# A change to a kernel

A Trainium2 kernel in raw Bass. Each change is traced through the code before it is run; then its result is given, and at the end why.

## The inputs

From the reference program:

~~~python
D_MODEL = 1024
BATCH = 1
SEQ = 256
DEPTH = 2
N_A_LAYERS = (DEPTH + 1) // 2
N_B_LAYERS = DEPTH // 2
N_DENSE = (DEPTH + 1) // 2
N_MOE = DEPTH // 2
MLA_HEADS = 8
QK_NOPE = 128
QK_ROPE = 64
V_HEAD = 128
Q_LORA = 384
KV_LORA = 256
ROPE_THETA = 10000.0
Q_BLOCK = 128
SWA_HEADS = 16
SWA_KV_HEADS = 2
SWA_HEAD_DIM = 64
WINDOW = 128
BLOCK = 128
REL_BUCKETS = 32
REL_MAX_DIST = 128
D_FF = 2816
N_EXPERTS = 8
TOP_K = 2
D_FF_EXPERT = 3584
EPS = 1e-6
NEG_INF = -1e30
kernel_name = "yoco_mla_swa_sink_t5_moe_trunk"
_drawn_inputs = setup_inputs
def setup_inputs(seed: int = 0) -> dict:
    key = jax.random.key(seed)
    ks = iter(jax.random.split(key, 40))
    f32 = jnp.float32
    def w(shape, fan_in):
        return jax.random.normal(next(ks), shape, f32) * (fan_in ** -0.5)
    def gain(shape):
        return 1.0 + 0.1 * jax.random.normal(next(ks), shape, f32)
    def small(shape, s=0.02):
        return s * jax.random.normal(next(ks), shape, f32)
    x = jax.random.normal(next(ks), (BATCH, SEQ, D_MODEL), f32)
    offset = jax.random.randint(next(ks), (BATCH, 1), 0, 1024, dtype=jnp.int32)
    positions = (offset + jnp.arange(SEQ, dtype=jnp.int32)[None, :]).astype(jnp.int32)
    kvw = SWA_KV_HEADS * SWA_HEAD_DIM
    return {
        "x": x,
        "positions": positions,
        "mla_w_in": w((N_A_LAYERS, D_MODEL, Q_LORA + KV_LORA + QK_ROPE), D_MODEL),
        "mla_g_q": gain((N_A_LAYERS, Q_LORA)),
        "mla_g_kv": gain((N_A_LAYERS, KV_LORA)),
        "mla_w_uq": w((N_A_LAYERS, Q_LORA, MLA_HEADS * (QK_NOPE + QK_ROPE)), Q_LORA),
        "mla_w_ukv": w((N_A_LAYERS, KV_LORA, MLA_HEADS * (QK_NOPE + V_HEAD)), KV_LORA),
        "mla_w_o": w((N_A_LAYERS, MLA_HEADS * V_HEAD, D_MODEL), MLA_HEADS * V_HEAD),
        "kv_g": gain((D_MODEL,)),
        "kv_w": w((D_MODEL, 2 * kvw), D_MODEL),
        "kv_b": small((2 * kvw,)),
        "swa_w_q": w((N_B_LAYERS, D_MODEL, SWA_HEADS * SWA_HEAD_DIM), D_MODEL),
        "swa_b_q": small((N_B_LAYERS, SWA_HEADS * SWA_HEAD_DIM)),
        "swa_sinks": small((N_B_LAYERS, SWA_HEADS), 0.5),
        "swa_w_o": w((N_B_LAYERS, SWA_HEADS * SWA_HEAD_DIM, D_MODEL), SWA_HEADS * SWA_HEAD_DIM),
        "swa_b_o": small((N_B_LAYERS, D_MODEL)),
        "rel_bias": small((REL_BUCKETS, SWA_HEADS), 0.5),
        "g_attn": gain((DEPTH, D_MODEL)),
        "g_ffn": gain((DEPTH, D_MODEL)),
        "ffn_w_gate": w((N_DENSE, D_MODEL, D_FF), D_MODEL),
        "ffn_w_up": w((N_DENSE, D_MODEL, D_FF), D_MODEL),
        "ffn_w_down": w((N_DENSE, D_FF, D_MODEL), D_FF),
        "moe_w_router": w((N_MOE, D_MODEL, N_EXPERTS), D_MODEL),
        "moe_w_gate": w((N_MOE, N_EXPERTS, D_MODEL, D_FF_EXPERT), D_MODEL),
        "moe_w_up": w((N_MOE, N_EXPERTS, D_MODEL, D_FF_EXPERT), D_MODEL),
        "moe_w_down": w((N_MOE, N_EXPERTS, D_FF_EXPERT, D_MODEL), D_FF_EXPERT),
        "g_final": gain((D_MODEL,)),
    }
def setup_inputs(seed=0):
    import zlib
    import numpy as np
    out = dict(_drawn_inputs(seed))
    spreads = {}
    factors = {'swa_b_q': 5.837, 'swa_sinks': 7.107}
    for name, (base, spread) in spreads.items():
        noise = np.random.default_rng([zlib.crc32(name.encode()), seed]).standard_normal(out[name].shape)
        drawn = base * np.exp(spread * noise) if base else spread * noise
        out[name] = __import__('jax').numpy.asarray(drawn.astype(out[name].dtype))
    for name, factor in factors.items():
        out[name] = (out[name] * factor).astype(out[name].dtype)
    return out
~~~

## The kernel

This version passes the check below. Parts that the changes do not touch are left out, as marked.

~~~python
from contextlib import ExitStack
import numpy as np
import concourse.bass as bass
from concourse import mybir
ALU = mybir.AluOpType
ACT = mybir.ActivationFunctionType
AX = mybir.AxisListType
F32 = mybir.dt.float32
F32R = mybir.dt.float32r
BF16 = mybir.dt.bfloat16
I32 = mybir.dt.int32
U32 = mybir.dt.uint32
P = 128
D = 1024
KD = D // P
S = 256
TT = S // P
EPS = 1e-6
NEG = -1e30
MH, NOPE, ROPE, VH = 8, 128, 64, 128
HALF = ROPE // 2
QL, KVL = 384, 256
MLA_SCALE = float((NOPE + ROPE) ** -0.5)
AH, KVH, HD = 16, 2, 64
G = AH // KVH
SWA_SCALE = float(HD ** -0.5)
WINDOW = 128
BUCKETS = 32
DFF = 2816
FC = 512
FCH = (DFF + FC - 1) // FC
NE, DFE = 8, 3584
HALF_F = DFE // 2
CH = HALF_F // 4
TILES = HALF_F // P
GROUPS = ((0, 5), (5, 10), (10, TILES))
SLOTS = 96
NARROW = 64
REST = SLOTS - NARROW
SWEEPS = -(-S // SLOTS)
ITEMS_MAX = NE * SWEEPS
# ... lines 42 to 50 stand in the diff
C_INV = C_THR + 1
C_MH = C_INV + HALF
C_N = C_MH + TT
V_GA0, V_GF0, V_GA1, V_KVG, V_GQ, V_GKV, V_KVB, V_BQ = 0, 8, 16, 24, 32, 35, 37, 38
V_N = V_BQ + G
MAGIC = 1.5 * 2.0 ** 23
TWO_PI = 2 * np.pi
C1 = float(np.float32(6.28125))
C2 = float(np.float32(np.round((TWO_PI - 6.28125) * 2 ** 20) / 2 ** 20))
C3 = float(np.float32(TWO_PI - 6.28125 - np.round((TWO_PI - 6.28125) * 2 ** 20) / 2 ** 20))
PI_LO = float(np.nextafter(np.float32(np.pi), np.float32(0)))
def constants():
    c = np.zeros((P, C_N), np.float32)
    r = np.arange(P)
    c[:, C_ID:C_ID + P] = np.eye(P)
    c[:, C_TRI:C_TRI + P] = r[:, None] < r[None, :]
    c[:, C_ONE:C_ONE + P] = 1.0
    causal = np.where(r[None, :] <= r[:, None], 0.0, NEG)
    c[:, C_MLA:C_MLA + P] = causal
    c[:, C_MLA + 2 * P:C_MLA + 3 * P] = causal
    c[:, C_WIN:C_WIN + P] = np.where(r[:, None] + P - r[None, :] < WINDOW, 0.0, NEG)
    c[:, C_WIN + P:C_WIN + 2 * P] = causal
    c[:, C_IOTA:C_IOTA + SLOTS] = np.arange(SLOTS)
    c[:, C_E8:C_E8 + NE] = np.arange(NE)
    exact = BUCKETS // 2
    log = [int(np.ceil(exact * 8.0 ** (j / 16) - 1e-9)) for j in range(1, BUCKETS - exact)]
    thr = [-1e9] + list(range(1, exact + 1)) + log
    c[:, C_THR] = np.tile(np.array(thr, np.float32), P // BUCKETS)
    c[:, C_INV:C_INV + HALF] = (10000.0 ** (-np.arange(HALF) / HALF)).astype(np.float32)
    c[:, C_MH:C_MH + TT] = -0.5
    return c
class Semaphores:
    def __init__(self, sem):
        self.consts_loaded = sem("consts_loaded")
        self.x_loaded0 = sem("x_loaded0")
        self.x_loaded1 = sem("x_loaded1")
        self.smalls_loaded = sem("smalls_loaded")
        self.biasrows_loaded = sem("biasrows_loaded")
        self.rel_loaded = sem("rel_loaded")
        self.out_stored = sem("out_stored")
        self.slot0 = sem("slot0")
        self.slot1 = sem("slot1")
        self.slot2 = sem("slot2")
        self.slot3 = sem("slot3")
        self.slot4 = sem("slot4")
        self.slot5 = sem("slot5")
        self.slot6 = sem("slot6")
        self.dve_chain = sem("dve_chain")
        self.act_chain = sem("act_chain")
        self.pool_chain = sem("pool_chain")
        self.vecT_mm = sem("vecT_mm")
        self.vecT_ready = sem("vecT_ready")
        self.ssq_ready = sem("ssq_ready")
        self.ms_ready = sem("ms_ready")
        self.rstd_ready = sem("rstd_ready")
# ... lines 106 to 148 left out
        self.fdown_mm = sem("fdown_mm")
# ... lines 150 to 180 left out
        self.piece_landed = [sem("piece_landed%d" % n) for n in range(LAPS)]
        self.ahead_loaded = sem("ahead_loaded")
        self.gu_read = sem("gu_read")
# ... lines 184 to 201 left out
def build(nc, x, positions, w_in, g_q, g_kv, w_uq, w_ukv, w_o, kv_g, kv_w, kv_b, swa_w_q, swa_b_q,
          swa_sinks, swa_w_o, swa_b_o, rel_bias, g_attn, g_ffn, f_gate, f_up, f_down, w_router,
          e_gate, e_up, e_down, g_final, consts, out):
    with ExitStack() as ctx:
# ... lines 206 to 215 left out
        ring = sb("ring", [P, RING, SLOT])
# ... lines 217 to 220 left out
        arena = sb("arena", [P, 12288])
# ... lines 222 to 240 left out
        used = [0]
        def carve(n, pattern=None, **dims):
            v = arena[:, used[0]:used[0] + n]
            used[0] += n
# ... lines 245 to 253 left out
        kr = carve(TT * P, "p (t n) -> p t n", t=TT)
        probs = carve(MH * 3 * P, "p (k n) -> p k n", k=MH)
        pT = carve(2 * 3 * P, "p (k n) -> p k n", k=2)
        cosn = carve(TT * 2 * HALF, "p (t n) -> p t n", t=TT)
        ang = carve(6 * TT * HALF, "p (a t n) -> p a t n", a=6, t=TT)
        rtmp = carve(2 * MH * HALF, "p (a n) -> p a n", a=2)
        mstat = carve(MH * 8, "p (k n) -> p k n", k=MH)
        QK_BANK = (2, 3, 6, 7, 6, 7, 6, 7)
        kT = xn[:].rearrange("p t n -> p (t n)").rearrange("p (k n) -> p k n", k=MH)
        v_rows = xT[:].rearrange("p k n -> p (k n)").rearrange("p (t n) -> p t n", t=TT)
        oT = xT2
        used[0] = 2 * 6 * S
        fhhT_hi = over("fhhT_hi", [P, 6, S], "arena", 0)
        fhhT_lo = over("fhhT_lo", [P, 6, S], "arena", 6 * S)
        xT_hi = over("xT_hi", [P, KD, S], "xT", 0)
        xT_lo = over("xT_lo", [P, KD, S], "xT2", 0)
        w_hi = over("w_hi", [P, 2, SLOT // 2], "ring", 5 * SLOT)
        w_lo = over("w_lo", [P, 2, SLOT // 2], "ring", 6 * SLOT)
        fhh = carve(2 * FC, "p (a n) -> p a n", a=2)
        fsg = carve(2 * FC, "p (a n) -> p a n", a=2)
        BIAS0 = used[0]
        bias0 = carve(AH * P, "p (k n) -> p k n", k=AH)
        bias1 = carve(AH * S, "p (k n) -> p k n", k=AH)
        onehot = sb("onehot", [P, 2, 3, P], BF16)
        assert used[0] <= 12288
        posq_i = sb("posq_i", [P, S], I32)
        posq = sb("posq", [P, S])
        posk_i = sb("posk_i", [P, 96], I32)
        posk = sb("posk", [P, 96])
        tabs_h = sb("tabs_h", [P, 2, 64])
        tabs = sb("tabs", [P, 64])
        tab_parts = sb("tab_parts", [P, 3, 64], BF16)
        used[0] = 0
        SCATTER_BANK = (6, 7, 6, 7)
        SWO_BANK = (5, 3, 0, 1)
        T_BANK = ((6, 7, 6), (0, 1, 2))
        GATHER_BANK, DOWN_BANK = 4, 6
        Q_BANK = (0, 5, 5, 5)
        sqT = carve(G * S, "p (k n) -> p k n", k=G)
        skT = carve(S)
        sv = carve(TT * P, "p (t n) -> p t n", t=TT)
        spT = carve(2 * 3 * P, "p (k n) -> p k n", k=2)
        grow = carve(D)
        assert used[0] <= BIAS0
        used[0] = BIAS0 + AH * 3 * P
        sstat = carve(8 * 2 * AH, "p (a b n) -> p a b n", a=8, b=2)
        soT = xT2
        bo_row = xn[:, 0, :]
        used[0] = 0
        sel = carve(TT * SLOTS, "p (t n) -> p t n", t=TT)
        selg = carve(TT * SLOTS, "p (t n) -> p t n", t=TT)
        sgt = carve(TT * P, "p (t n) -> p t n", t=TT)
        xgT = carve(KD * SLOTS, "p (k n) -> p k n", k=KD)
        hh = carve(HALF_F)
        sg = carve(2 * CH, "p (a n) -> p a n", a=2)
# ... lines 309 to 317 stand in the diff
        win, wuq, wukv, wo = (rows_of(w[0]) for w in (w_in, w_uq, w_ukv, w_o))
        fg, fu, fd = (rows_of(w[0]) for w in (f_gate, f_up, f_down))
        kvw, swq, swo = rows_of(kv_w), rows_of(swa_w_q[0]), rows_of(swa_w_o[0])
        stream = [
            ("win_q", win[:, :, 0:QL], KD, QL, s.latq_mm, 2),
            ("win_kv", win[:, :, QL:QL + KVL + ROPE], KD, KVL + ROPE, s.latkv_mm, 2),
            ("uq0", wuq[:, :, 0:768], 3, 768, s.qrope_mm, 2),
            ("uq1", wuq[:, :, 768:1536], 3, 768, s.qrope_mm, 4),
            ("ukv", wukv, 2, 2048, s.ukv_v_mm, 4),
            ("wo0", wo[:, :, 0:512], KD, 512, s.wo_mm, 4),
            ("wo1", wo[:, :, 512:1024], KD, 512, s.wo_mm, 4),
        ]
        def f_cols(c):
            return min(FC, DFF - c * FC)
        units = []
        for c in range(FCH):
            nk = SLOT // 2 // f_cols(c)
            for kind in "gu":
                units += [(kind, c, k0, nk, f_cols(c)) for k0 in range(0, KD, nk)]
            if c >= 1:
                units += [("d", c - 1, half, f_cols(c - 1) // P, 512) for half in range(2)]
        units.append(("d", FCH - 1, 0, f_cols(FCH - 1) // P, D))
        NU = len(units)
        def units_of(kind, c):
            return [q for q, u in enumerate(units) if u[0] == kind and u[1] == c]
        downs = [(c, t, half, units_of("d", c)[half]) for c in range(FCH - 1) for half in range(2) for t in range(TT)]
        downs += [(FCH - 1, t, half, NU - 1) for t in range(TT) for half in range(2)]
        def used_up(q):
            if units[q][0] == "d":
                return s.fdown_mm, 1 + max(n for n, d in enumerate(downs) if d[3] == q)
            return s.fgu_mm, sum(1 for u in units[:q + 1] if u[0] != "d")
        rows_T_after = {(0, 0): units_of("g", 1)[0], (0, 1): units_of("g", 1)[1]}
        for c in range(1, FCH - 1):
            rows_T_after[(c, 0)] = units_of("d", c - 1)[1]
            rows_T_after[(c, 1)] = units_of("g", c + 1)[0]
        for t in range(TT):
            rows_T_after[(FCH - 1, t)] = units_of("d", FCH - 2)[0]
        def rows_T_of(q):
            return [ct for ct in rows_T_after if rows_T_after[ct] == q]
        BIAS_UNIT0 = 1
        assert BIAS_UNIT0 + BIAS_ROUNDS <= NU
        def bias_round_of(q):
            return q - BIAS_UNIT0 if 0 <= q - BIAS_UNIT0 < BIAS_ROUNDS else None
        def ffn_piece(kind, c):
            name, n, last = "f%s%d" % (kind, c), f_cols(c), units_of(kind, c)[-1]
            if kind == "d":
                return (name, fd[:, 4 * c:4 * c + n // P, :], n // P, D, s.wlo_ready, last + 1)
            return (name, (fg if kind == "g" else fu)[:, :, c * FC:c * FC + n], KD, n, s.wlo_ready, last + 1)
        for c in range(FCH):
            stream += [ffn_piece("g", c), ffn_piece("u", c)]
            if c >= 1:
                stream.append(ffn_piece("d", c - 1))
        stream.append(ffn_piece("d", FCH - 1))
        stream += [
            ("kvw", kvw, KD, 256, s.sv_mm, 2),
            ("wq0", swq[:, 0:4, :], 4, D, s.sq_mm, 4),
            ("wq1", swq[:, 4:8, :], 4, D, s.sq_mm, 4),
            ("swo0", swo[:, :, 0:512], KD, 512, s.swo_mm, 4),
            ("swo1", swo[:, :, 512:1024], KD, 512, s.swo_mm, 4),
        ]
        DENSE = len(stream)
        where = {t[0]: n for n, t in enumerate(stream)}
        slot_of = [5, 6] + [(n - (DENSE - 2)) % 5 for n in range(DENSE - 2)]
        fill_of = [sum(1 for m in range(n + 1) if slot_of[m] == slot_of[n]) for n in range(DENSE)]
        def earlier_fill(n, slot):
            return max([m for m in range(n) if slot_of[m] == slot], default=None)
        def w_of(name):
            n = where[name]
            _, _, k, cols, _, _ = stream[n]
            return ring[:, slot_of[n], 0:k * cols].rearrange("p (k n) -> p k n", k=k)
        def weights_here(eng, name):
            n = where[name]
            eng.wait_ge(slot_landed[slot_of[n]], 16 * fill_of[n])
        def unit_of_weights(q):
            kind, c, k0, nk, cols = units[q]
# ... lines 393 to 400 stand in the diff
        whole = ring[:].rearrange("p a n -> p (a n)")
        def place(m):
            return PIECE * ((FIRST_AT + m) % LAPS)
        def dense_under(m):
            return range(place(m) // SLOT, (place(m) + PIECE - 1) // SLOT + 1)
        def piece_here(eng, i, m):
# ... lines 407 to 412 stand in the diff
        def down_pieces(r):
            return range(2 * LAPS + D * r // PIECE, 2 * LAPS + (D * r + D - 1) // PIECE + 1)
        def last_down_row(m):
            return (PIECE * (m + 1 - 2 * LAPS) - 1) // D
        eg = e_gate[0].rearrange("e (k p) f -> p e k f", p=P)
        eu = e_up[0].rearrange("e (k p) f -> p e k f", p=P)
        ed = e_down[0].rearrange("e (a p j) n -> p e a (j n)", a=2, p=P)
        def x_gained(t, b):
            v = (fsg if t == 0 else fhh)[:, b, :]
            return v.rearrange("p (k n) -> p k n", k=4)
        def hidden_T_place(part, c, t):
            j0 = 0 if c < FCH - 1 else 4
            return part[:, j0:j0 + f_cols(c) // P, t * P:(t + 1) * P]
        def hidden_T_rows(part, c):
            j0 = 0 if c < FCH - 1 else 4
            return part[:, j0:j0 + f_cols(c) // P, :]
        def hidden_T_bank(c, t):
            c0 = 0 if c < FCH - 1 else t * f_cols(c)
            return ps[:, 4, c0:c0 + f_cols(c)].rearrange("p (j n) -> p j n", n=P)
        def both_or(c, t):
            return 2 * FCH if c == FCH - 1 else 2 * c + t + 1
        block = ctx.enter_context(nc.Block())
        @block.sync
        def _(sp):
            for t, landed in enumerate((s.x_loaded0, s.x_loaded1)):
                sp.dma_start(h[:, t, :], x[0, t * P:(t + 1) * P, :]).then_inc(landed, 16)
            loads = [
                (vecs[V_GA0:V_GA0 + 8, :], g_attn[0].rearrange("(k n) -> k n", n=P)),
                (vecs[V_GF0:V_GF0 + 8, :], g_ffn[0].rearrange("(k n) -> k n", n=P)),
                (vecs[V_GA1:V_GA1 + 8, :], g_attn[1].rearrange("(k n) -> k n", n=P)),
                (vecs[V_KVG:V_KVG + 8, :], kv_g.rearrange("(k n) -> k n", n=P)),
                (vecs[V_GQ:V_GQ + 3, :], g_q[0].rearrange("(k n) -> k n", n=P)),
                (vecs[V_GKV:V_GKV + 2, :], g_kv[0].rearrange("(k n) -> k n", n=P)),
                (vecs[V_KVB:V_KVB + 1, :], kv_b[0:P].rearrange("(k n) -> k n", n=P)),
                (vecs[V_BQ:V_BQ + G, 0:HD], swa_b_q[0, 0:512].rearrange("(k n) -> k n", n=HD)),
                (vecs[V_BQ:V_BQ + G, HD:P], swa_b_q[0, 512:1024].rearrange("(k n) -> k n", n=HD)),
                (pos_i[:], positions[0].rearrange("(t p) -> p t", p=P)),
            ]
            sp.dma_start(cst[:], consts).then_inc(s.consts_loaded, 16)
            for dst, src in loads:
                sp.dma_start(dst, src, allow_slow_non_contiguous=dst.dtype == I32).then_inc(s.smalls_loaded, 16)
            for n, (name, src, k, cols, _, _) in enumerate(stream):
                old = earlier_fill(n, slot_of[n])
                if old is not None:
                    sp.wait_ge(stream[old][4], stream[old][5])
                sp.dma_start(w_of(name), src).then_inc(slot_landed[slot_of[n]], 16)
            def piece_of_expert(m, expert):
# ... lines 460 to 466 stand in the diff
                        sp.wait_ge(s.down_mm, i * (2 * TILES) + (last_down_row(m + 2 * LAPS) + 2 - 2 * TILES))
                        return
                    for sl in dense_under(m):
                        if sl >= 5:
                            sp.wait_ge(*used_up(NU - 1))
# ... lines 472 to 494 stand in the diff
            sp.wait_ge(s.counts_ready, 1)
            items = sp.value_load(n_items[0:1, 0:1], min_val=NE, max_val=ITEMS_MAX)
            for sweep in range(1, SWEEPS):
                with sp.If(items > sweep * NE):
                    with sp.Fori(0, NE) as e:
                        load_item(e + sweep * NE, e, False)
                with sp.Else():
                    sp.nop()
            sp.wait_ge(s.out_stored, 32)
        @block.gpsimd
        def _(pool):
            more = [
                (posq_i[:], positions[0:1, :].to_broadcast([P, S])),
                (kvb_row[:], kv_b[P:2 * P].rearrange("(a n) -> a n", a=1)),
                (wr[:], w_router[0].rearrange("(k p) e -> p k e", p=P)),
                (sinks_h[:], swa_sinks[0:1, :].to_broadcast([P, AH])),
            ]
            for kk in range(4):
                more.append((posk_i[32 * kk:32 * kk + 32, 0:64], positions[0:1, 64 * kk:64 * kk + 64].to_broadcast([32, 64])))
                more.append((posk_i[32 * kk:32 * kk + 32, 64:96], positions[0:1, 32 * kk:32 * kk + 32].to_broadcast([32, 32])))
            done = [0]
            def rstd(dst, src, n=1):
                done[0] += 1
                pool.wait_ge(s.ms_ready, done[0])
                nc.gpsimd.tensor_tensor(stat[:, dst:dst + n], stat[:, src:src + n], cst[:, C_MH:C_MH + n], ALU.pow).then_inc(s.rstd_ready, 1)
            def rstd_rows():
                for t in range(TT):
                    rstd(4 + t, 2 + t)
            pool.wait_ge(s.consts_loaded, 16)
            rstd_rows()
            for dst, src in more:
                pool.dma_start(dst, src).then_inc(s.biasrows_loaded, 16)
            rstd(12, 8, 2)
            rstd(14, 10, 2)
            nc.gpsimd.memset(tabs_h[:], 0.0).then_inc(s.pool_chain, 1)
            pool.wait_ge(s.pool_chain, 1)
            for kk in range(4):
                c = slice(AH * kk, AH * kk + AH)
                pool.dma_start(tabs_h[32 * kk:32 * kk + 32, 0, c], rel_bias).then_inc(s.rel_loaded, 16)
                pool.dma_start(tabs_h[32 * kk + 1:32 * kk + 32, 1, c], rel_bias[0:31, :]).then_inc(s.rel_loaded, 16)
            rstd_rows()
            rstd_rows()
            pool.wait_ge(s.sv_mm, 2)
            pool.dma_start(bo_row, swa_b_o[0:1, :].to_broadcast([P, D])).then_inc(s.rel_loaded, 16)
            pool.dma_start(grow, g_ffn[1:2, :].to_broadcast([P, D])).then_inc(s.rel_loaded, 16)
            pool.wait_ge(s.rel_loaded, 16 * 10)
            pool.wait_ge(s.xn_ready, 6)
            for t in range(TT):
                nc.gpsimd.tensor_tensor(h[:, t, :], h[:, t, :], bo_row, ALU.add).then_inc(s.bo_added, 1)
# ... lines 544 to 553 stand in the diff
            def squares(t):
                act.activation(xn[:, t, :], h[:, t, :], ACT.Square, accum_out=stat[:, t:t + 1]).then_inc(s.ssq_ready, 1)
            act.wait_ge(s.x_loaded0, 16)
            squares(0)
            act.wait_ge(s.x_loaded1, 16)
            squares(1)
            act.wait_ge(s.vecT_mm, 1)
            act.copy(vecT[:], ps[:, 0, 0:V_N]).then_inc(s.vecT_ready, 1)
            act.wait_ge(s.rope_arg, 2)
            act.activation(cosn[:, :, HALF:2 * HALF], ang[:, 4], ACT.Sin).then_inc(s.sincos_ready, 1)
            act.activation(cosn[:, :, 0:HALF], ang[:, 5], ACT.Sin).then_inc(s.sincos_ready, 1)
            for t in range(TT):
                act.wait_ge(s.latq_mm, t + 1)
                act.activation(cq[:, t, :], ps[:, 4 + t, 0:QL], ACT.Square, accum_out=stat[:, t:t + 1]).then_inc(s.ssq_ready, 1)
            for t in range(TT):
                act.wait_ge(s.latkv_mm, t + 1)
                act.activation(ckv[:, t, :], ps[:, 6 + t, 0:KVL], ACT.Square, accum_out=stat[:, 6 + t:7 + t]).then_inc(s.ssq_ready, 1)
            for u in range(8):
                if u == 2:
                    act.wait_ge(s.cT_mm, 2)
                    for k in range(2):
                        act.activation(ckvT[:, k, :], ps[:, 0, k * S:(k + 1) * S], ACT.Copy, scale=gcol(V_GKV, k)).then_inc(s.ckvT_ready, 1)
                    act.wait_ge(s.cT_mm, 3)
                    act.copy(krT, ps[:, 1, 0:S]).then_inc(s.krT_ready, 1)
                act.wait_ge(s.qk_mm, u + 1)
                dst = qT if u < 4 else kT
                act.copy(dst[:, 2 * (u % 4):2 * (u % 4) + 2, :], ps[:, QK_BANK[u], :].rearrange("p (k n) -> p k n", k=2)).then_inc(s.qk_ready, 1)
            for n in range(4):
                t, half = n // 2, n % 2
                act.wait_ge(s.ukv_v_mm, n + 1)
                act.copy(v_rows[:, t, half * 512:(half + 1) * 512], ps[:, n, :]).then_inc(s.v_ready, 1)
            for i in range(MH + 1):
                if i < MH:
                    act.wait_ge(s.negmax_ready, 2 * i + 2)
                    st = mstat[:, i, :]
                    act.activation(probs[:, i, 0:P], probs[:, i, 0:P], ACT.Exp, scale=MLA_SCALE, bias=st[:, 2:3],
                                   accum_out=st[:, 4:5]).then_inc(s.exp_ready, 1)
                    act.activation(probs[:, i, P:3 * P], probs[:, i, P:3 * P], ACT.Exp, scale=MLA_SCALE, bias=st[:, 3:4],
                                   accum_out=st[:, 5:6]).then_inc(s.exp_ready, 1)
                if i >= 1:
                    act.wait_ge(s.pT_mm, i)
                    if i >= 3:
                        act.wait_ge(s.pv_mm, i - 2)
                    act.copy(pT[:, (i - 1) % 2, :], ps[:, 4 + (i - 1) % 2, 0:3 * P]).then_inc(s.pT_ready, 1)
            def w_hi_part(q):
                w, hi, _ = unit_of_weights(q)
                weights_here(act, "f%s%d" % units[q][:2])
                if q >= 2:
                    act.wait_ge(*used_up(q - 2))
                act.copy(hi, w).then_inc(s.whi_ready, 1)
            w_hi_part(0)
            w_hi_part(1)
            for t in range(TT):
                act.wait_ge(s.h_attn0, 2 * t + 2)
                squares(t)
# ... lines 609 to 611 left out
            for q in range(2, NU + 2):
                if q < NU:
                    w_hi_part(q)
                kind, c = units[q - 2][:2]
                if kind == "g" and q - 2 == units_of("g", c)[-1]:
# ... lines 617 to 653 left out
            def swa_out(i):
                g, v = i // 2, i % 2
                part = 64 * (g % 2)
                act.wait_ge(s.spv_mm, i + 1)
                act.copy(soT[part:part + 64, 4 * v + g // 2, :], ps[part:part + 64, 6 + i % 2, 0:S]).then_inc(s.soT_ready, 1)
# ... lines 659 to 685 left out
            def silu_part(i, n, narrow):
# ... lines 687 to 689 left out
                if narrow:
                    act.activation(sg[0:NARROW, a, :], ps[64:64 + NARROW, c, 0:CH], ACT.Silu).then_inc(s.sg_ready, 2)
# ... lines 692 to 695 left out
            def hhT_evac(i, half, n, narrow):
                act.wait_ge(s.tr_mm, i * 6 + (3 * half + n + 2))
                m = NARROW if narrow else SLOTS
# ... lines 699 to 706 left out
            act.copy(xgT[:, 4:8, :].rearrange("p k n -> p (k n)"), ps[:, GATHER_BANK + 1, 0:4 * SLOTS]).then_inc(s.xgT_ready_a, 2)
            act.wait_ge(s.counts_ready, 1)
            items = act.value_load(n_items[0:1, 0:1], min_val=NE, max_val=ITEMS_MAX)
            def act_item(i, narrow):
# ... lines 711 to 718 left out
                act.copy(xgT[:, 4:8, :].rearrange("p k n -> p (k n)"), ps[:, GATHER_BANK + 1, 0:4 * SLOTS]).then_inc(s.xgT_ready_a, 1)
                act.wait_ge(s.down_mm, i * (2 * TILES) + (2 * TILES + 1))
                if narrow:
                    act.copy(ysb[0:NARROW, 0:512], ps[0:NARROW, DOWN_BANK, :]).then_inc(s.y_ready_a, 1)
                    return
                act.copy(ysb[NARROW:SLOTS, 512:1024], ps[SLOTS:P, DOWN_BANK, :]).then_inc(s.act_chain, 1)
# ... lines 725 to 740 left out
        def _(pe):
# ... lines 742 to 820 left out
            def scores(i):
                b, part = i % 4, 64 * (i % 2)
                if i >= 4:
                    pe.wait_ge(s.s_ready, i - 3)
                for t, c0, n in ((0, 0, P), (1, P, 2 * P)):
                    pe.matmul(ps[:, b, c0:c0 + n], qT[:, i, t * P:(t + 1) * P], kT[:, i, 0:n], start=True, stop=False)
                    mm = pe.matmul(ps[:, b, c0:c0 + n], qrT[part:part + 64, i // 2, t * P:(t + 1) * P], krT[part:part + 64, 0:n],
# ... lines 828 to 870 left out
            def ffn_passes(out, lhs, rhs_hi, rhs_lo, nk, first, last, t):
                c = slice(t * P, (t + 1) * P)
                for k in range(nk):
                    pe.matmul(out, lhs[0][:, k, c], rhs_hi[:, k, :], start=(first and k == 0), stop=False)
# ... lines 875 to 879 left out
            def gu_passes(q, t):
                kind, c, k0, nk, cols = units[q]
                _, hi, lo = unit_of_weights(q)
                x = [v[:, k0:k0 + nk, :] for v in (xT_hi, xT_lo)]
                return ffn_passes(ps[:, 2 * t + (kind == "u"), 0:cols], x, hi, lo, nk, k0 == 0, k0 + nk == KD, t)
            def gu_unit(q):
                kind, c, k0, _, _ = units[q]
                if k0 == 0 and c >= 1:
                    pe.wait_ge(*((s.fsg_ready, 2 * c) if kind == "g" else (s.fhh_ready, 2 * c)))
# ... lines 889 to 897 left out
            def d_unit(q):
# ... lines 899 to 902 left out
                for n, (_, t, half, qd) in enumerate(downs):
# ... lines 904 to 987 left out
            def sscores(i):
# ... lines 989 to 993 left out
                b, part = 2 + i % 3, 64 * v
                for t, c0, n in ((0, 0, P), (1, P, 2 * P)):
                    mm = pe.matmul(ps[:, b, c0:c0 + n], sqT[part:part + 64, g, t * P:(t + 1) * P], skT[part:part + 64, 0:n],
# ... lines 997 to 1005 left out
            def spv(i):
# ... lines 1007 to 1010 left out
                part = 64 * (g % 2)
                o = ps[part:part + 64, 6 + i % 2, :]
# ... lines 1013 to 1024 left out
            def swo_product(n, tiles, first, last):
                t, half = n // 2, n % 2
                w = w_of("swo%d" % half)
                for k in tiles:
                    mm = pe.matmul(ps[:, SWO_BANK[n], :], soT[:, k, t * P:(t + 1) * P], w[:, k, :],
                                   start=(first and k == tiles[0]), stop=(last and k == tiles[-1]))
# ... lines 1031 to 1068 left out
                    mm = pe.matmul(ps[:, 2, t * NE:(t + 1) * NE], xT[:, k, t * P:(t + 1) * P], wr[:, k, :], start=(k == 0), stop=(k == KD - 1))
                mm.then_inc(s.router_mm, 1)
            pe.wait_ge(s.route_mask, 1)
            tri, ones = cst[:, C_TRI:C_TRI + P], cst[:, C_ONE:C_ONE + P]
            m0, m1 = rt[:, 0, 8:16], rt[:, 1, 8:16]
            pe.matmul(ps[:, 1, 0:8], tri, m0, start=True, stop=True)
            pe.matmul(ps[:, 1, 8:16], ones, m0, start=True, stop=False)
            pe.matmul(ps[:, 1, 8:16], tri, m1, start=False, stop=True)
            pe.matmul(ps[:, 1, 16:24], ones, m0, start=True, stop=False)
            pe.matmul(ps[:, 1, 16:24], ones, m1, start=False, stop=True).then_inc(s.route_cum_mm, 1)
            def gather():
                for k in range(KD):
                    for t in range(TT):
                        mm = pe.matmul(ps[:, GATHER_BANK + k // 4, (k % 4) * SLOTS:(k % 4 + 1) * SLOTS], xn[:, t, k * P:(k + 1) * P], sel[:, t, :],
                                       start=(t == 0), stop=(t == TT - 1))
                mm.then_inc(s.gath_mm, 1)
            def wide_step(bank, slots, left, right, first, last):
                thirds = [slots[:, 32 * j:32 * j + 32] for j in range(3)]
                for j in range(3):
                    pe.matmul(ps[32 * j:32 * j + 32, bank, :], thirds[j], left, start=first, stop=last)
                pe.matmul(ps[SLOTS:P, bank, :], thirds[2], right, start=first, stop=last)
                for j, cols in ((0, 0), (1, 0), (0, LASTQ), (1, LASTQ)):
                    q = 32 * j + cols // 4
                    mm = pe.matmul(ps[q:q + 32, bank + 1, 0:LASTQ], thirds[j], right[:, cols:cols + LASTQ], start=first, stop=last)
                return mm
            def wide_products(i, half, k, lhs, wg, wu):
                thirds = [lhs[:, 32 * j:32 * j + 32] for j in range(3)]
                first, last = k == 0, k == KD - 1
                def gates_of(c):
                    for e in range(2):
                        for j in range(2):
                            q = 64 * e + 32 * j
                            pe.matmul(ps[q:q + 32, 4 + c // 2, 0:CH], thirds[j], wg[:, (c + e) * CH:(c + e + 1) * CH], start=first, stop=last)
                def ups_of(c):
                    for j in range(3):
                        pe.matmul(ps[32 * j:32 * j + 32, c, 0:CH], thirds[j], wu[:, c * CH:(c + 1) * CH], start=first, stop=last)
                    mm = pe.matmul(ps[SLOTS:P, c, 0:CH], thirds[2], wg[:, c * CH:(c + 1) * CH], start=first, stop=last)
                    if last:
                        mm.then_inc(s.gu_mm, 1)
                    return mm
                for c in (0, 2):
                    if first and half == 1:
                        pe.wait_ge(s.hh_ready, i * 8 + (c + 3))
                    gates_of(c)
                    ups_of(c)
                    mm = ups_of(c + 1)
                return mm
            def narrow_products(i, half, k, lhs, wg, wu):
                for c in range(4):
                    if k == 0 and half == 1:
                        pe.wait_ge(s.hh_ready, i * 8 + (c + 2))
                    cols = slice(c * CH, (c + 1) * CH)
                    pe.matmul(ps[0:NARROW, c, 0:CH], lhs, wu[:, cols], start=(k == 0), stop=(k == KD - 1))
                    mm = pe.matmul(ps[64:64 + NARROW, c, 0:CH], lhs, wg[:, cols], start=(k == 0), stop=(k == KD - 1))
                    if k == KD - 1:
# ... lines 1124 to 1140 stand in the diff
                    pe.wait_ge(s.y_ready_a, i + 1)
                    pe.wait_ge(s.y_ready_v, i + 1)
                    pe.wait_ge(s.sgt_ready, i + 1)
                for half in range(2):
                    j = 2 * t + half
                    if t == 1:
                        pe.wait_ge(s.h_added, i * 4 + (half + 2))
                    pe.matmul(ps[:, SCATTER_BANK[j], :], sgt[0:SLOTS, t, :], ysb[0:SLOTS, half * 512:(half + 1) * 512],
                              start=True, stop=True).then_inc(s.scat_mm, 1)
            def scatter_T(i):
                pe.wait_ge(s.selg_ready, i * 2 + 3)
                pe.wait_ge(s.h_added, i * 4 + 5)
                pe.transpose(ps[0:SLOTS, 7, 0:P], selg[:, 0, :], ident)
                pe.transpose(ps[0:SLOTS, 7, P:2 * P], selg[:, 1, :], ident).then_inc(s.sgt_mm, 1)
            def hidden_T(i, half, n, narrow):
                if n == 0:
                    pe.wait_ge(s.hh_ready, i * 8 + (4 * half + 5))
                if half == 0 and n == 1:
                    pe.wait_ge(s.sgt_ready, i + 2)
                if half == 0 and n == 2:
                    pe.wait_ge(s.hhT_ready, i * 6 + 2)
                j0, j1 = GROUPS[n]
                for j in range(j0, j1):
                    m = NARROW if narrow and j > j0 else SLOTS
                    c0 = (j - j0) * SLOTS
                    mm = pe.transpose(ps[:, T_BANK[half][n], c0:c0 + m], hh[0:m, :].rearrange("m (p j) -> m j p", j=TILES)[:, j, :], ident[0:m, 0:m])
                mm.then_inc(s.tr_mm, 1)
            def down(i, half, j, narrow):
                r = half * TILES + j
                for m in down_pieces(r):
                    if r == 0 or m not in down_pieces(r - 1):
                        piece_here(pe, i, m)
                if r == 0:
                    pe.wait_ge(s.hhT_ready, i * 6 + 4)
                elif half == 1 and j in (0, 5, 10):
                    pe.wait_ge(s.hhT_ready, i * 6 + (5 + j // 5))
                w = down_row(r)
                first, last = r == 0, r == 2 * TILES - 1
                if narrow:
                    lhs = hhT[:, half, j, 0:NARROW]
                    pe.matmul(ps[0:NARROW, DOWN_BANK, :], lhs, w[:, 0:512], start=first, stop=last)
                    mm = pe.matmul(ps[64:64 + NARROW, DOWN_BANK + 1, :], lhs, w[:, 512:1024], start=first, stop=last)
                else:
                    mm = wide_step(DOWN_BANK, hhT[:, half, j, :], w[:, 0:512], w[:, 512:1024], first, last)
                mm.then_inc(s.down_mm, 1)
            for q in (s.gu_mm, s.gu_read, s.tr_mm, s.down_mm, s.gath_mm, s.sgt_mm, s.scat_mm):
                pe.sem_inc(q, 1)
            pe.wait_ge(s.sel_ready, 3)
            gather()
            pe.wait_ge(s.counts_ready, 1)
            items = pe.value_load(n_items[0:1, 0:1], min_val=NE, max_val=ITEMS_MAX)
            def pe_item(i, narrow):
                for k in range(KD):
                    products(i, 0, k, narrow)
# ... lines 1195 to 1221 left out
        def _(dve):
# ... lines 1223 to 1366 left out
            def evac_xT_split(t):
# ... lines 1368 to 1372 left out
                for b in range(2):
                    part = (slice(None), slice(4 * b, 4 * b + 4), slice(t * P, (t + 1) * P))
                    dve.wait_ge(s.xg_ready, 2 * t + b + 1)
                    dve.wait_ge(s.xhi_ready, 2 * t + b + 1)
                    dve.tensor_tensor(xT_lo[part], x_gained(t, b), xT_hi[part].bitcast(F32), ALU.subtract).then_inc(s.xT_ready, 1)
# ... lines 1378 to 1422 left out
            for q in range(1, NU):
# ... lines 1424 to 1434 left out
                for n, d in enumerate(downs):
# ... lines 1436 to 1530 left out
            for w in range(SWEEPS):
                wide_w = dve.tensor_scalar(wide[:, w * NE:(w + 1) * NE], counts, w * SLOTS + NARROW + 0.5, None, ALU.is_ge)
# ... lines 1533 to 1537 left out
            dve.tensor_copy(xgT[:, 0:4, :].rearrange("p k n -> p (k n)"), ps[:, GATHER_BANK, 0:4 * SLOTS]).then_inc(s.xgT_ready_v, 1)
# ... lines 1539 to 1553 left out
            def dve_item(i, narrow):
# ... lines 1555 to 1562 left out
                for n in range(8):
                    half, c, a = n // 4, n % 4, n % 2
                    m = NARROW if narrow else SLOTS
# ... lines 1566 to 1569 left out
                dve.tensor_copy(xgT[:, 0:4, :].rearrange("p k n -> p (k n)"), ps[:, GATHER_BANK, 0:4 * SLOTS]).then_inc(s.xgT_ready_v, 1)
                dve.wait_ge(s.down_mm, i * (2 * TILES) + (2 * TILES + 1))
                if narrow:
                    dve.tensor_copy(ysb[0:NARROW, 512:1024], ps[64:64 + NARROW, DOWN_BANK + 1, :]).then_inc(s.y_ready_v, 1)
                else:
                    dve.tensor_copy(ysb[0:NARROW, 512:768], ps[0:NARROW, DOWN_BANK + 1, 0:LASTQ]).then_inc(s.y_last, 1)
                    dve.tensor_copy(ysb[0:NARROW, 768:1024], ps[64:64 + NARROW, DOWN_BANK + 1, 0:LASTQ]).then_inc(s.y_ready_v, 1)
# ... lines 1577 to 1590 left out
def kernel(**inputs):
# ... lines 1592 to 1595 left out
    for name in _INS:
        a = np.ascontiguousarray(inputs[name])
        arrays["in_" + name] = a
        args.append(nc.dram_tensor("in_" + name, a.shape, mybir.dt.from_np(a.dtype), kind="ExternalInput").ap())
    arrays["consts"] = constants()
    args.append(nc.dram_tensor("consts", (P, C_N), F32, kind="ExternalInput").ap())
    args.append(nc.dram_tensor("out_0", (1, S, D), F32, kind="ExternalOutput").ap())
# ... lines 1603 to 1605 left out
~~~

## The check

Each version is built for the chip and then run in the instruction-level simulator with its race detector on. The run must end, and the outputs must be finite and agree with the reference within bounds. A version can fail by a data race, a semaphore race, a deadlock, NaN or inf, wrong values, a read of memory that it has not written, or a refusal by the build. The simulator fills memory that was never written with NaN and refuses most reads of bytes that still belong to an earlier tile.

## Change 1, to the kernel above

~~~diff
--- before.py
+++ after.py
@@ -42,9 +42,9 @@
 LASTQ = 256
 RING = 7
 SLOT = 4096
-PIECE = HALF_F
-LAPS = 16
-FIRST_AT = 12
+PIECE = 2 * HALF_F
+LAPS = 8
+FIRST_AT = 6
 C_ID, C_TRI, C_ONE, C_MLA, C_WIN, C_IOTA = 0, 128, 256, 384, 768, 1024
 C_E8 = C_IOTA + SLOTS
 C_THR = C_E8 + NE
@@ -309,9 +309,9 @@
         hhT = carve(2 * TILES * SLOTS, "p (a j n) -> p a j n", a=2, j=TILES)
         ysb = carve(D)
         gfin = xT2[:].rearrange("p k n -> p (k n)")[:, 0:D]
-        AHEAD = (LAPS, LAPS + 1)
-        ahead = arena[:, 12288 - 2 * PIECE:12288].rearrange("p (a n) -> p a n", a=2)
-        assert used[0] <= 12288 - 2 * PIECE
+        AHEAD = LAPS
+        ahead = arena[:, 12288 - PIECE:12288]
+        assert used[0] <= 12288 - PIECE
         BIAS_ROUNDS = S // 8
         def rows_of(w):
             return w.rearrange("(k p) n -> p k n", p=P)
@@ -393,8 +393,8 @@
             w = w_of("f%s%d" % (kind, c))
             w = w[:, :, k0 * cols:(k0 + 1) * cols] if kind == "d" else w[:, k0:k0 + nk, :]
             return [w] + [v[:, q % 2, 0:nk * cols].rearrange("p (k n) -> p k n", k=nk) for v in (w_hi, w_lo)]
-        pieces = [(kind, half, k) for half in range(2) for k in range(KD) for kind in "gu"]
-        pieces += [("d", half, part) for half in range(2) for part in range(8)]
+        pieces = [(kind, half, part) for half in range(2) for part in range(KD // 2) for kind in "gu"]
+        pieces += [("d", half, part) for half in range(2) for part in range(4)]
         NP = len(pieces)
         assert NP % LAPS == 0
         ppos = {p_: m for m, p_ in enumerate(pieces)}
@@ -407,6 +407,8 @@
             eng.wait_ge(s.piece_landed[m % LAPS], i * (16 * NP // LAPS) + 16 * (m // LAPS + 1))
         def piece(m):
             return whole[:, place(m):place(m) + PIECE]
+        def two_rows(v):
+            return v.rearrange("p (k n) -> p k n", k=2)
         def down_row(r):
             c0 = (place(2 * LAPS) + D * r) % (LAPS * PIECE)
             return whole[:, c0:c0 + D]
@@ -460,7 +462,7 @@
                 kind, half, part = pieces[m]
                 if kind == "d":
                     return ed[:, expert, half, part * PIECE:(part + 1) * PIECE]
-                return (eg if kind == "g" else eu)[:, expert, part, half * HALF_F:(half + 1) * HALF_F]
+                return (eg if kind == "g" else eu)[:, expert, 2 * part:2 * part + 2, half * HALF_F:(half + 1) * HALF_F]
             def room_for(i, m, first):
                 if m < LAPS:
                     if not first:
@@ -472,23 +474,22 @@
                         else:
                             sp.wait_ge(*stream[earlier_fill(DENSE, sl)][4:6])
                     return
-                kind, half, k = pieces[m - LAPS]
-                if kind == "u":
+                kind, half, part = pieces[m - LAPS]
+                if kind == "u" and not (first and m - 1 == AHEAD):
                     return
-                if k < KD - 1:
-                    sp.wait_ge(s.gu_read, i * (2 * KD - 2) + (half * (KD - 1) + k + 2))
+                if part < 3:
+                    sp.wait_ge(s.gu_read, i * 6 + (half * 3 + part + 2))
                 else:
                     sp.wait_ge(s.gu_mm, i * 8 + (4 * half + 5))
             def load_item(i, expert, first):
                 for m in range(NP):
-                    if first and m == 10:
+                    if first and m == 5:
                         sp.wait_ge(s.spT_mm, AH)
-                        for n, ma in enumerate(AHEAD):
-                            sp.dma_start(ahead[:, n, :], piece_of_expert(ma, expert)).then_inc(s.ahead_loaded, 16)
-                    if first and m in AHEAD:
+                        sp.dma_start(two_rows(ahead), piece_of_expert(AHEAD, expert)).then_inc(s.ahead_loaded, 16)
+                    if first and m == AHEAD:
                         continue
                     room_for(i, m, first)
-                    sp.dma_start(piece(m), piece_of_expert(m, expert)).then_inc(s.piece_landed[m % LAPS], 16)
+                    sp.dma_start(piece(m) if pieces[m][0] == "d" else two_rows(piece(m)), piece_of_expert(m, expert)).then_inc(s.piece_landed[m % LAPS], 16)
             load_item(0, 0, True)
             with sp.Fori(1, NE) as i:
                 load_item(i, i, False)
@@ -544,10 +545,9 @@
             rstd_rows()
             pool.wait_ge(s.swo_mm, 4)
             pool.dma_start(gfin, g_final.rearrange("(a n) -> a n", a=1).to_broadcast([P, D])).then_inc(s.rel_loaded, 16)
-            pool.wait_ge(s.ahead_loaded, 32)
+            pool.wait_ge(s.ahead_loaded, 16)
             pool.wait_ge(s.gu_read, 2)
-            for n, m in enumerate(AHEAD):
-                nc.gpsimd.tensor_copy(piece(m), ahead[:, n, :]).then_inc(s.piece_landed[m % LAPS], 16)
+            nc.gpsimd.tensor_copy(piece(AHEAD), ahead).then_inc(s.piece_landed[AHEAD % LAPS], 16)
             rstd_rows()
         @block.scalar
         def _(act):
@@ -1124,17 +1124,19 @@
                         mm.then_inc(s.gu_mm, 1)
                 return mm
             def products(i, half, k, narrow):
-                mg, mu = ppos[("g", half, k)], ppos[("u", half, k)]
-                piece_here(pe, i, mg)
-                piece_here(pe, i, mu)
+                mg, mu = ppos[("g", half, k // 2)], ppos[("u", half, k // 2)]
+                if k % 2 == 0:
+                    piece_here(pe, i, mg)
+                    piece_here(pe, i, mu)
+                wg, wu = two_rows(piece(mg))[:, k % 2, :], two_rows(piece(mu))[:, k % 2, :]
                 if half == 0 and k == 0:
                     pe.wait_ge(s.xgT_ready_a, i + 2)
                     pe.wait_ge(s.xgT_ready_v, i + 2)
                 if narrow:
-                    mm = narrow_products(i, half, k, xgT[:, k, 0:NARROW], piece(mg), piece(mu))
+                    mm = narrow_products(i, half, k, xgT[:, k, 0:NARROW], wg, wu)
                 else:
-                    mm = wide_products(i, half, k, xgT[:, k, :], piece(mg), piece(mu))
-                if k < KD - 1:
+                    mm = wide_products(i, half, k, xgT[:, k, :], wg, wu)
+                if k % 2 == 1 and k < KD - 1:
                     mm.then_inc(s.gu_read, 1)
             def scatter(i, t):
                 if t == 0:
~~~

### Trace

1. The hunks, in order.
 - Constants: `PIECE = 2 * HALF_F`, `LAPS = 8`, `FIRST_AT = 6` (ring tiling, `piece_landed` list).
 - `AHEAD = LAPS`; `ahead` becomes one flat arena view.
 - `pieces`: two weight rows per gate/up piece, four pieces per half for down.
 - New `two_rows` view helper.
 - `piece_of_expert`: source slices `2 * part:2 * part + 2`.
 - `room_for`: `gu_read` counts of 6 per item, plus an exception for a `u` piece.
 - `load_item`: trigger moves to `m == 5`, one ahead DMA, 3-D destinations.
 - Pool: waits `ahead_loaded` 16, one `tensor_copy`.
 - PE `products`: waits only on even k, takes row views, increments `gu_read` on odd k.

2. Ring geometry. HALF_F is 1792, so PIECE is 3584 and LAPS * PIECE = 28672 = 7 * 4096, the whole ring. `place(0)` = 6 * 3584 = 21504, equal to the earlier 12 * 1792. `place(1)` = 25088, `place(2)` = 0, `place(7)` = 17920. The last element of piece 1 is 28671, in bounds.

3. Piece list. Gate/up: 2 * 4 * 2 = 16, down: 8, so NP = 24 and 24 % 8 = 0. Down pieces begin at index 16 = 2 * LAPS, the base that `down_pieces` and `down_row` use. One half of down is 14 * 1024 = 14336 = 4 * 3584, so `part * PIECE` covers it exactly. Row 0 sits at 21504; row 7 wraps to 0; row 27 ends at 21503. Row 3 covers 3072..4095 of the down data, hence pieces 16 and 17, and `down_pieces(3)` gives both. Down placement agrees with its loads.

4. Do the first eight loads still wait for the dense weights beneath them? `dense_under(0)` gives slots 5, 6; m=1 gives 6; m=2 gives 0; m=3 gives 0, 1; m=4 gives 1, 2; m=5 gives 2, 3; m=6 gives 3, 4; m=7 gives 4, 5. Slots 5 and 6 wait on `used_up(NU - 1)`, the others on the last dense user. Every overlapped slot appears, so a piece straddling two slots takes both waits.

5. The arena view. `ahead` is `arena[:, 12288 - PIECE:12288]`, elements 8704..12287, the same bytes as two pieces of 1792. Bias tables (5120..11263) and `sstat` (11264..11519) lie partly there. Is the DMA issued earlier than before? Piece 5 is at 3 * 3584 = 10752, the place of the former piece 10. The m=2 load has already waited `swo_mm` at 4, and `spT_mm` at AH is still waited. The attention output product consumes everything derived from those tables. The issue point is unchanged.

6. The ahead piece. `pieces[8]` is ("g", 1, 0), rows k=0,1 of half 1. `two_rows(ahead)` is [128, 2, 1792]; the source `eg[:, expert, 0:2, 1792:3584]` has that shape. One DMA raises `ahead_loaded` to 16, and `pool.wait_ge(s.ahead_loaded, 16)` needs the full count, which the Trainium skill's DMA page gives as the point when all data has landed. Pool copies SBUF to SBUF, [128, 3584] each, which is legal for GpSimd.

7. Does Pool overwrite piece 0 while PE reads it? `place(8)` = `place(0)`. PE starts `gu_read` at 1 by `pe.sem_inc(q, 1)`; the first increment now rides the last matmul of k=1 (`if k % 2 == 1 and k < KD - 1`). So `pool.wait_ge(s.gu_read, 2)` means that both rows of pieces 0 and 1 are read. The skill's TensorE page says matmuls complete in program order, so the last one covers the earlier ones.

8. Piece 9, ("u", 1, 0), formerly half of the ahead pair, is now an ordinary DMA. Since m=8 takes `continue`, its `room_for` never runs, and a `u` piece normally returns unwaited. Is piece 1 overwritten early? The condition `kind == "u" and not (first and m - 1 == AHEAD)` is false at m=9 with 8 == 8, so it falls through with part 0, half 0: wait `gu_read` >= 2. That closes it. In non-first items m=8 takes the wait and m=9 follows on the same queue.

9. `gu_read` counts. Per half k=1, 3, 5 increment: 3; per item 6. After half h, part p of item i the value is 1 + 6i + 3h + p + 1, exactly `i * 6 + (half * 3 + part + 2)`. Item 0: m=10 waits 3, m=12 waits 4, m=16 waits 5, m=20 waits 7. At part 3 (m=14, m=22) the wait is `gu_mm` at `i * 8 + (4 * half + 5)`: 5 and 9. Four increments per half come from the k=7 matmuls, and the last one follows all reads of g and u. At k=7 no second `then_inc` is attached. Item 7, m=16 waits 47 = 1 + 42 + 4, consistent.

10. Next item's first lap. `last_down_row(m + 16)` = (3584 * (m + 1) - 1) // 1024: 3 for m=0, 6 for m=1, 27 for m=7. With `down_mm` starting at 1, row r of item i-1 finishes at 28(i-1) + r + 2, the waited value. The partial row at the piece's end is included, so no row is still being read.

11. `piece_landed`: 16 * 24 // 8 = 48 per item. `piece_here` for piece 8, item 0, waits 32 on semaphore 0: 16 from DMA piece 0, 16 from Pool. Could piece 16's DMA increment supply that 32 first? Its issue waits `gu_read` >= 5, which follows PE's wait on piece 8. Likewise 9 follows PE's reads of 1, and 17 follows 16's wait. Across items, reloads follow down rows whose `piece_here` came earlier, such as row 3 for piece 17 before the m=1 reload. No wait can be met by the wrong increments.

12. PE operands. `two_rows(piece(mg))[:, k % 2, :]` is [128, 1792], contiguous, matching the former `piece(mg)`; DMA row j of part p is weight row 2p + j, so k = 2p + j agrees with `xgT[:, k, :]`. Skipping `piece_here` on odd k is covered by the even trip on the same engine, k being taken in order in the printed half-0 loop. The half-1 loop is left out.

13. Cycles. Pieces 0..7 are issued without any half-0 reads of this item; half 0 then lets 8..15 load; half 1 lets 16..23 load; down rows release the next lap. Pool's copy waits for `ahead_loaded`, from the DMA that SP issues before piece 5, and for `gu_read` 2, reached from half 0. No link points back.

14. Weighing: no fault follows from the printed lines. The riskiest new access is the DMA of piece 9 over piece 1, closed by `not (first and m - 1 == AHEAD)` with the `gu_read` wait at 2. The forecast is a pass, with small doubt from the unseen half-1 loop.

Verdict before the run: it passes the check (chance of passing: 93 in 100).

### Result

The version passed the check. It also gave the right result on a Trainium2 chip.

## Why change 1 passed

A near version failed with a data race:

~~~text
RaceCondition: Single-core race (core 0)
WRITE(ring) without proper synchronization with prior op WRITE(ring) that updates piece_landed1 to 16, but this WRITE only waited on piece_landed1 >= 0. Both are SDMA packets (numbered per (queue, engine) ring, over the whole run, in the order their producers registered them): prior is packets on HWDGE queue of SP (qSPDynamicHW) engines 0,1,2,3,4,5,6,7,8,9,10,11,12,13,14,15 (#44 on engine 0); current is packets on HWDGE queue of SP (qSPDynamicHW) engines 0,1,2,3,4,5,6,7,8,9,10,11,12,13,14,15 (#52 on engine 0): same ring (engine 0), but no packet from #44 up to (not including) #52 carries DMB o [cut]
[cut]
~~~

From that version to this one:

~~~diff
--- before.py
+++ after.py
@@ -476,5 +476,5 @@
                     return
                 kind, half, part = pieces[m - LAPS]
-                if kind == "u":
+                if kind == "u" and not (first and m - 1 == AHEAD):
                     return
                 if part < 3:
~~~

The place most easily broken is piece 9, `("u", 1, 0)`, in the first item. Its place is that of piece 1, which PE reads in half 0. A load over a `u` piece normally returns from `room_for` without a wait, because the load issued just before it on the same queue has already waited on `gu_read` or `gu_mm`. With `AHEAD = LAPS` only piece 8 goes through `ahead`; `if first and m == AHEAD:` then `continue` skips that piece's `room_for`, so its wait is skipped too. The former pair `(LAPS, LAPS + 1)` took both pieces out of the loop, so no `u` piece lost its partner.

The line `if kind == "u" and not (first and m - 1 == AHEAD):` sends piece 9 on to `sp.wait_ge(s.gu_read, i * 6 + (half * 3 + part + 2))`, which is `gu_read` >= 2. PE reaches 2 after k = 1, having waited for piece 1 to land.

The near version has plain `if kind == "u":`. Its message shows two SP writes to `ring`, the prior one bringing `piece_landed1` to 16, the later one having waited only for 0. Semaphore 1 serves pieces 1, 9 and 17, and its first 16 comes from piece 1. The later write is piece 9: the line that differs changes nothing but m = 9 of the first item, and with it the version passes. The rule, that a DMA overwriting an earlier one's bytes must be ordered behind its completion, comes from the message and the Trainium skill's DMA page.

The trace in hindsight. The forecast was right. Step 8 decided it: it saw that `continue` drops piece 8's wait and that the new condition gives piece 9 `gu_read` >= 2. The near version's race confirms that piece 9 was the weak point. The recounts hold: ring total 28672, `gu_read` 47 for item 7 at m = 16, 48 increments per item on each `piece_landed`, last down rows 3, 6 and 27. One statement is false, in step 5: the m=2 load covers slot 0 alone, whose last dense piece is `kvw`, so it waits `sv_mm` at 2. `swo_mm` is first waited at m=5, through slot 3, after the `ahead` DMA has been issued; what guards that DMA is `sp.wait_ge(s.spT_mm, AH)`. The conclusion that the issue point is unchanged still holds, since the loads before it cover slots 0, 1, 2, 5 and 6 in both versions. Step 12 and the closing doubt name the left-out half-1 loop, and step 9's order of `gu_read` increments rests partly on it; the pass settles both for the simulator, and the right chip result agrees. Step 5 also rests on left-out users of the bias tables, settled by the simulator's pass in the same way.

To carry over. When a change takes one load out of an ordered series and feeds it another way, check whether a later load on that queue relied on the skipped load's wait, and trace the first one that now has none.
